# A change to a kernel

A Trainium2 kernel in Tile for eight cores. Each change is traced through the code before it is run; then its result is given, and at the end why.

## The inputs

From the reference program:

~~~python
D_MODEL = 1024
BATCH = 1
SEQ = 1024
DEPTH = 1
HEAD_DIM = 64
BLOCK_Q = 128
N_SB_HEADS = 4
DIL_PATTERNS = ((128, 1), (512, 4), (2048, 16))
N_DIL_GROUPS = len(DIL_PATTERNS)
N_DIL_HEADS = 4
N_FOX_HEADS = 4
N_DIFF_HEADS = 4
DIFF_QK_DIM = HEAD_DIM // 2
N_BRANCH = 4
BRANCH_WIDTH = 4 * HEAD_DIM
D_FF = 4 * D_MODEL
RMS_EPS = 1e-6
N_ALIBI = N_DIL_GROUPS * N_DIL_HEADS + N_DIFF_HEADS
SB_W = N_SB_HEADS * HEAD_DIM
DIL_W = N_DIL_GROUPS * N_DIL_HEADS * HEAD_DIM
FOX_W = N_FOX_HEADS * HEAD_DIM
DIFF_QK_W = N_DIFF_HEADS * 2 * DIFF_QK_DIM
DIFF_V_W = N_DIFF_HEADS * HEAD_DIM
GATE_W = N_BRANCH * D_MODEL
SPLIT_SIZES = (SB_W,) * 3 + (DIL_W,) * 3 + (FOX_W,) * 3 + (N_FOX_HEADS,) + (DIFF_QK_W, DIFF_QK_W, DIFF_V_W) + (GATE_W,)
D_IN = sum(SPLIT_SIZES)
SPLIT_OFFSETS = tuple(sum(SPLIT_SIZES[:i + 1]) for i in range(len(SPLIT_SIZES) - 1))
kernel_name = 'hybrid_gated_four_mixer_decoder'
_drawn_inputs = setup_float32
def setup_float32(seed: int = 0) -> dict:
    key = jax.random.key(0)
    ks = jax.random.split(key, 16)
    nrm = lambda k, shape, scale: jax.random.normal(k, shape, jnp.float32) * scale
    return {
        'x': nrm(ks[0], (BATCH, SEQ, D_MODEL), 1.0),
        'mix_norm_g': 1.0 + nrm(ks[1], (DEPTH, D_MODEL), 0.05),
        'w_in': nrm(ks[2], (DEPTH, D_MODEL, D_IN), D_MODEL ** -0.5),
        'b_forget': jax.random.uniform(ks[3], (DEPTH, N_FOX_HEADS), jnp.float32, 1.0, 4.0),
        'lambda_q1': nrm(ks[4], (DEPTH, DIFF_QK_DIM), 0.1),
        'lambda_k1': nrm(ks[5], (DEPTH, DIFF_QK_DIM), 0.1),
        'lambda_q2': nrm(ks[6], (DEPTH, DIFF_QK_DIM), 0.1),
        'lambda_k2': nrm(ks[7], (DEPTH, DIFF_QK_DIM), 0.1),
        'diff_norm_g': 1.0 + nrm(ks[8], (DEPTH, HEAD_DIM), 0.05),
        'w_branch': nrm(ks[9], (DEPTH, N_BRANCH, BRANCH_WIDTH, D_MODEL), BRANCH_WIDTH ** -0.5),
        'w_out': nrm(ks[10], (DEPTH, D_MODEL, D_MODEL), D_MODEL ** -0.5),
        'mlp_norm_g': 1.0 + nrm(ks[11], (DEPTH, D_MODEL), 0.05),
        'w_up': nrm(ks[12], (DEPTH, D_MODEL, D_FF), D_MODEL ** -0.5),
        'w_down': nrm(ks[13], (DEPTH, D_FF, D_MODEL), D_FF ** -0.5),
        'final_norm_g': 1.0 + nrm(ks[14], (D_MODEL,), 0.05),
    }
def setup_float32(seed=0):
    import zlib
    import numpy as np
    out = dict(_drawn_inputs(seed))
    spreads = {}
    factors = {'lambda_k1': 3.351, 'lambda_q2': 6.506, 'lambda_k2': 6.227, 'diff_norm_g': 2.957}
    for name, (base, spread) in spreads.items():
        noise = np.random.default_rng([zlib.crc32(name.encode()), seed]).standard_normal(out[name].shape)
        drawn = base * np.exp(spread * noise) if base else spread * noise
        out[name] = __import__('jax').numpy.asarray(drawn.astype(out[name].dtype))
    for name, factor in factors.items():
        out[name] = (out[name] * factor).astype(out[name].dtype)
    return out
def setup_inputs():
    return {k: jnp.asarray(v).astype(jnp.bfloat16) for k, v in setup_float32(0).items()}
~~~

## The kernel

This version passes the check below. Parts that the changes do not touch are left out, as marked.

~~~python
import numpy as np
import ml_dtypes
from concourse import mybir, bass
from concourse.replica_groups import get_dma_mask_from_physical, logical_to_physical_core_id
from concourse.libnrt import PhysicalAddress
AF = mybir.ActivationFunctionType
AL = mybir.AluOpType
AX = mybir.AxisListType
BF = mybir.dt.bfloat16
F32 = mybir.dt.float32
NEG = -1.0e30
KB = 1024
MASKS = ["Z0", "Z1", "Z2", "SC0", "Z3", "Z4", "Z5", "SC1", "TC0", "TC1", "ST0", "ST1", "SN0", "SN1",
         "D0S", "D0S_", "D0S__", "D0T", "D0T_", "D0T__", "D1Sp", "D1Sd", "D1Td", "D1Tp", "D2T", "D2S",
         "UGE", "UOX", "UXO", "MONE"]
MI = {n: i for i, n in enumerate(MASKS)}
def _bf(a):
    return np.asarray(a, dtype=np.float32).astype(ml_dtypes.bfloat16)
def _masks():
    out = np.zeros((2, 128, len(MASKS), 128), np.float32)
    a = np.arange(128)
    row, col = a[:, None], a[None, :]
    for r in range(2):
        def put(n, v):
            out[r, :, MI[n], :] = v
        def neg(ok):
            return np.where(ok, 0.0, NEG)
# ... lines 28 to 55 left out
def _pieces(v):
    v = np.asarray(v, np.float64)
    hi = v.astype(ml_dtypes.bfloat16).astype(np.float64)
    mid = (v - hi).astype(ml_dtypes.bfloat16).astype(np.float64)
    lo = (v - hi - mid).astype(ml_dtypes.bfloat16).astype(np.float64)
    return [hi, mid, lo]
# ... lines 62 to 85 left out
def _f32c():
    out = np.zeros((128, 132), np.float32)
    out[:, 0:128] = np.eye(128)
    out[0:4, 128:132] = np.triu(np.ones((4, 4)), 1)
    return out
def input_shard_spec():
    return {}
def kernel(tc, ins, outs):
    nc = tc.nc
    pe, act, dve, pool, sp = nc.tensor, nc.scalar, nc.vector, nc.gpsimd, nc.sync
    ET = mybir.EngineType
    GROUP = [list(range(8))]
# ... lines 98 to 105 left out
    DS = 32 ** -0.5
    with tc.sbuf_pool(name="cst", bufs=1) as cp, tc.sbuf_pool(name="main", bufs=1) as mp, \
            tc.psum_pool(name="ps", bufs=1) as pp:
        def bank(shape, dt=F32, name="T", tag="T"):
            return pp.tile(shape, dt, name=name, tag=tag, bufs={"T": 3, "O": 2, "gp": 1, "S": 2}[tag])
        def mt(shape, dt, name, off, bufs=1, tag=None):
            return mp.tile(shape, dt, name=name, tag=tag or name, bufs=bufs, offset=int(off * KB))
        xt = mt([128, 4, 1024], BF, "xt", 0)
        idt = cp.tile([128, 128], BF, name="idt")
        ident = idt[:]
        gT = cp.tile([128, 8], BF, name="gT")
        W = mt([128, 8, 14, 64], BF, "W", 16)
        WV = mt([128, 8, 257], BF, "WV", 30)
        WG = mt([128, 8, 768], BF, "WG", 42.25)
# ... lines 120 to 125 left out
        def xload(j):
            sp.dma_start(out=xt[:, j, :], in_=xv[bass.ds(pr, 1), j].rearrange("o i d -> (o i) d"))
        for j in range(2):
            xload(j)
        def wcol(dst, base):
            sp.dma_start(out=dst, in_=w_in[:, :, bass.ds(ph * 64 + base, 64)])
        for s, base in enumerate((512, 2304, 3584, 4356)):
# ... lines 133 to 139 left out
        QA = mt([128, 5, 512], BF, "QA", 74.25)
        SBQ = mt([64, 512], BF, "SBQ", 80.25)
        KA = mt([128, 8, 512], BF, "KA", 66.25)
        SBK = mt([64, 2, 512], BF, "SBK", 81.25)
        mk = cp.tile([128, len(MASKS), 128], BF, name="mk")
        def M(n, w=1):
            return mk[:, MI[n]:MI[n] + w, :].rearrange("p m c -> p (m c)")
# ... lines 147 to 156 left out
        bfg = cp.tile([128, 1], BF, name="bfg")
        sp.dma_start(out=bfg[:], in_=ins["b_forget"][0:1, bass.ds(ph, 1)].broadcast_to([128, 1]))
        fc = cp.tile([128, 132], F32, name="fc")
        sp.dma_start(out=fc[:], in_=c_f[:, :])
        identf, upper = fc[:, 0:128], fc[0:4, 128:132]
        ab = cp.tile([4, 2], F32, name="ab")
        sp.dma_start(out=ab[:], in_=c_ab[bass.ds(pr, 1)].rearrange("a o c -> (a o) c").broadcast_to([4, 2]))
        zero = cp.tile([128, 512], BF, name="zero")
# ... lines 165 to 167 left out
        def spin(n):
            for m in range(n):
                pe.matmul(bank([128, 512], name="spin", tag=("O", "gp")[m % 2])[:], lhsT=zero[:, 0:128], rhs=zero[:], start=True, stop=True)
        spin(14)
        mhalf = cp.tile([128, 8], F32, name="mhalf")
        pool.memset(mhalf[:], -0.5)
        warm = cp.tile([128, 1], F32, name="warm")
# ... lines 175 to 182 left out
        gF = cp.tile([128, 8], F32, name="gF")
        dve.tensor_copy(gF[:], gT[:])
        ss = cp.tile([128, 4], F32, name="ss")
        rs = cp.tile([128, 4], F32, name="rs")
        fl = cp.tile([128, 8], F32, name="fl")
        def square(t):
            sq = mt([128, 1024], BF, "sq", 120.75, bufs=2)
            act.activation(sq[:], xt[:, t, :], AF.Square, accum_out=ss[:, t:t + 1])
        def stat(t):
            dve.tensor_scalar(ss[:, t:t + 1], ss[:, t:t + 1], 1.0 / 1024, 1e-6, AL.mult, AL.add)
            pool.tensor_tensor(rs[:, t:t + 1], ss[:, t:t + 1], mhalf[:, 0:1], AL.pow)
        def scale(t):
            dve.tensor_scalar(xt[:, t, :], xt[:, t, :], rs[:, t:t + 1], None, AL.mult)
            ta = bank([128, 5, 128], BF, name="ta")
            tb = bank([128, 3, 128], BF, name="tb", tag="S")
            for k in range(8):
                pe.transpose(ta[:, k, :] if k < 5 else tb[:, k - 5, :], xt[:, t, k * 128:(k + 1) * 128], ident)
            return ta, tb
        def evac(t, tp):
            c = slice(t * 128, (t + 1) * 128)
            dve.tensor_tensor(hT[:, 0:5, c], tp[0][:], gT[:, 0:5].unsqueeze(2).broadcast_to([128, 5, 128]), AL.mult)
            for k in range(5, 8):
                act.activation(hT[:, k, c], tp[1][:, k - 5, :], AF.Copy, scale=gF[:, k:k + 1])
        def vproj(t):
            pv = bank([128, 257], name="pv", tag="O")
            for k in range(8):
                pe.matmul(pv[:], lhsT=hT[:, k, t * 128:(t + 1) * 128], rhs=WV[:, k, :],
                          start=k == 0, stop=k == 7)
            act.activation(Vt[:, t, :, 0:64], pv[:, 0:256].rearrange("p (m c) -> p m c", c=64), AF.Copy)
            act.activation(fl[:, t:t + 1], pv[:, 256:257], AF.Copy)
        tps = {}
        def khalf(ps, t0):
            c = slice(t0 * 128, t0 * 128 + 256)
            for k in range(8):
                pe.matmul(ps[:, c], lhsT=W[:, k, 2:4, :].rearrange("p s c -> p (s c)"), rhs=hT[:, k, c],
                          start=k == 0 and t0 == 0, stop=k == 7, skip_group_check=True)
# ... lines 219 to 241 left out
        def proj(slots, tag="T"):
            ps = bank([128, 512], name="pj", tag=tag)
            for k in range(8):
                pe.matmul(ps[:], lhsT=W[:, k, 2 * slots:2 * slots + 2, :].rearrange("p s c -> p (s c)"), rhs=hT[:, k, :],
                          start=k == 0, stop=k == 7)
            return ps
        def perm(ap, c):
            return ap.rearrange("p (m c) -> p c m", c=c)
        SBKf = SBK[:].rearrange("p a c -> p (a c)")
        KF = KA[:].rearrange("p s c -> p (s c)")
        spt = mt([128, 8, 512], BF, "spt", 88.75)
        def zstep(S):
            j0 = S % 4
            w = 512 - 128 * j0
            z = bank([128, 512], name="z", tag="O")
            pe.matmul(z[:, 0:w], lhsT=SBKf[:, S * 128:(S + 1) * 128], rhs=SBQ[:, j0 * 128:512], start=True, stop=True)
            s = spt[:, S, 0:w]
            act.activation(s, z[:, 0:w], AF.Softplus)
            pool.tensor_tensor(s[:, 0:128], s[:, 0:128], M(f"ST{S // 4}"), AL.mult)
        ps = kps
        act.activation(SBK[:, 0, :], ps[0:64, :], AF.Copy)
        act.activation(KA[0:64, 0, :], ps[64:128, :], AF.Copy)
        ps = proj(3, "S")
# ... lines 265 to 280 left out
        lamv = cp.tile([128, 4, 32], BF, name="lamv")
        for n, nm_ in enumerate(("lambda_q1", "lambda_k1", "lambda_q2", "lambda_k2")):
            sp.dma_start(out=lamv[:, n, :], in_=ins[nm_][0:1, :].broadcast_to([128, 32]))
        dg = cp.tile([128, 64], BF, name="dg")
        sp.dma_start(out=dg[:], in_=ins["diff_norm_g"][0:1, :].broadcast_to([128, 64]))
        g2T = cp.tile([128, 8], BF, name="g2T")
        sp.dma_start(out=g2T[:], in_=ins["mlp_norm_g"][0].rearrange("(k p) -> p k", p=128))
        xl = cp.tile([128, 1024], BF, name="xl")
        sp.dma_start(out=xl[:], in_=ins["x"][0, bass.ds(pid * 128, 128), :])
        nm = cp.tile([128, 6, 4], BF, name="nm")
        nmp = cp.tile([128, 3, 2, 2], BF, name="nmp")
        junk = cp.tile([128, 512], BF, name="junk")
        tm = cp.tile([128, 12], F32, name="tm")
        MZ = M("Z0", 8).rearrange("p (o c) -> p o c", o=2)
        def masked_max(out, scores, mask, init=3.0e38):
            n = [int(v) for v in scores.shape[1:]]
            jk = junk[:, 0:int(np.prod(n))]
            if len(n) == 2:
                jk = jk.rearrange("p (a b) -> p a b", a=n[0])
            dve.tensor_tensor_reduce(jk, scores, mask, -1.0, init, AL.add, AL.min, out)
        def maxrow(slot, tag="T"):
            mr = bank([1, 512], name="mr", tag=tag)
            for j in range(4):
                pe.matmul(mr[0:1, j * 128:(j + 1) * 128], lhsT=nm[:, slot, j:j + 1], rhs=ident, start=True, stop=True)
            return mr
        def smax_diff():
            for j in range(4):
                w = (j + 1) * 128
                m = MZ[:, :, 512 - w:512]
                for part in range(1 if j < 2 else 2):
                    tiles = [bank([128, 512], name="S", tag="S" if j in (0, 2) and part == 0 or j == 3 and part == 0 else "T") for c in range(2)]
                    for o in (range(2) if j < 2 else (part,)):
                        x0 = o * w if j < 2 else 0
                        for c in range(2):
                            rows = slice(64 * c, 64 * c + 36)
                            pe.matmul(tiles[c][:, x0:x0 + w], lhsT=QA[rows, 4, j * 128:(j + 1) * 128],
                                      rhs=KA[rows, 6 + o, 0:w], start=o == 0 or j >= 2, stop=o == 1 or j >= 2,
                                      skip_group_check=True)
                    for c in range(2):
                        t_, q_ = tm[:, 4 * c + j:4 * c + j + 1], nm[:, 1 + c, j:j + 1]
                        if j < 2:
                            masked_max(q_, tiles[c][:, 0:2 * w].rearrange("p (o c) -> p o c", o=2), m)
                        elif part == 0:
                            masked_max(t_, tiles[c][:, 0:w], m[:, 0])
                        else:
                            masked_max(q_, tiles[c][:, 0:w], m[:, 1], t_)
                    yield
        def setmax_diff():
            mrs = [maxrow(1), maxrow(2)]
            act.activation(QA[32:33, 4, :], mrs[0][0:1, :], AF.Copy)
            dve.tensor_copy(QA[96:97, 4, :], mrs[1][0:1, :])
        ps = proj(0)
        act.activation(SBQ[:], ps[0:64, :], AF.Copy, scale=0.125)
        act.activation(QA[0:64, 0, :], ps[64:128, :], AF.Copy, scale=0.125)
        ps = proj(2)
        act.activation(QA[0:64, 1, :], ps[0:64, :], AF.Copy, scale=0.125)
        dve.tensor_scalar(QA[0:32, 4, :], ps[64:96, :], DS, None, AL.mult)
        dve.tensor_scalar(QA[64:96, 4, :], ps[96:128, :], DS, None, AL.mult)
        zstep(0)
        zstep(1)
        ps = proj(4)
        dve.tensor_scalar(QA[0:64, 2, :].rearrange("p (c m) -> p c m", c=2), perm(ps[0:64, :], 2), 0.125, None, AL.mult)
        act.activation(QA[0:64, 3, :].rearrange("p (c m) -> p c m", c=8), perm(ps[64:128, :], 8), AF.Copy, scale=0.125)
        sdiff = smax_diff()
        next(sdiff)
        zstep(2)
        zstep(3)
        nbf = cp.tile([128, 1], F32, name="nbf")
        pool.tensor_scalar(nbf[:], bfg[:], -1.0, None, AL.mult)
        fsp = cp.tile([128, 8], F32, name="fsp")
        act.activation(fsp[:], fl[:], AF.Softplus, scale=-1.0, bias=nbf[:])
        ps = proj(5)
        dve.tensor_copy(KA[0:64, 4, :].rearrange("p (c m) -> p c m", c=2), perm(ps[0:64, :], 2))
        act.activation(KA[0:64, 5, :].rearrange("p (c m) -> p c m", c=8), perm(ps[64:128, :], 8), AF.Copy)
        next(sdiff)
        zstep(4)
        zstep(5)
        next(sdiff)
        ftp = bank([4, 2, 128], F32, name="ftp", tag="gp")
        for o in range(2):
            pe.matmul(ftp[:, o, :], lhsT=fsp[:, 4 * o:4 * o + 4], rhs=identf, start=True, stop=True)
        fo = cp.tile([4, 2, 128], F32, name="fo")
        fg = cp.tile([4, 128], F32, name="fg")
        fcum = cp.tile([4, 128], F32, name="fcum")
        fone = cp.tile([4, 128], F32, name="fone")
        pool.memset(fone[:], 1.0)
        dve.tensor_copy(fo[:], ftp[:])
        pool.tensor_tensor(fg[:], fo[:, 0, :], fo[:, 1, :], AL.add)
        dve.tensor_tensor_scan(fcum[:], fone[:], fg[:], 0.0, AL.mult, AL.add)
        ps = proj(6)
        VT = mt([128, 512], BF, "VT", 96.75)
        act.activation(VT[0:64, :].rearrange("p (c m) -> p c m", c=2), perm(ps[0:64, :], 2), AF.Copy)
        act.activation(VT[64:128, :].rearrange("p (c m) -> p c m", c=8), perm(ps[64:128, :], 8), AF.Copy)
        next(sdiff)
        zstep(6)
        zstep(7)
        foff = cp.tile([4, 1], F32, name="foff")
        cn = cp.tile([4, 2, 128], F32, name="cn")
        pc = cp.tile([4, 3, 2, 128], BF, name="pc")
        def cumulate():
            fof = bank([4, 1], name="fof")
            pe.matmul(fof[:], lhsT=upper, rhs=fcum[:, 127:128], start=True, stop=True)
            dve.tensor_copy(foff[:], fof[:])
            dve.tensor_scalar(fcum[:], fcum[:], foff[:], None, AL.add)
            for o in range(2):
                dve.scalar_tensor_tensor(cn[:, o, :], fo[:, 1 - o, :], ab[:, o:o + 1], fcum[:], AL.mult, AL.add)
            yield
            for n in range(3):
                act.activation(pc[:, n], cn[:], AF.Copy)
                if n < 2:
                    pool.tensor_tensor(cn[:], cn[:], pc[:, n], AL.subtract)
                for o in range(2):
                    sp.dma_start(out=KA[65 + n:66 + n, 2 * o, :].rearrange("p (j c) -> p j c", c=128), in_=pc[:, n, o, :])
                yield
        sp2 = mt([128, 768], BF, "sp2", 108.75)
        off2 = (None, 0, 384, 640)
        for j in range(1, 4):
            w = 512 - 128 * j
            pool.tensor_tensor(sp2[:, off2[j]:off2[j] + w], spt[:, j, 0:w], spt[:, 4 + j, 0:w], AL.add)
        wo = mt([128, 8, 1024], BF, "wo", 126.75)
        wov = ins["w_out"][0].rearrange("(k p) d -> p k d", p=128)
        sp.dma_start(out=wo[:, 0:4], in_=wov[:, 0:4])
        mrow = cp.tile([1, 512], F32, name="mrow")
        Y = mt([128, 4, 4, 64], BF, "Y", 118.75)
        rec = cp.tile([128, 4, 4], F32, name="rec")
        G = mt([128, 8, 6, 64], BF, "G", 102.75)
        def smax_dense(slot, ks):
            for j in range(4):
                w = (j + 1) * 128
                m = MZ[:, :, 512 - w:512]
                S = None
                for o in range(2):
                    if S is None or j >= 2:
                        S, c = bank([128, 512], name="S", tag="S"), 0
                    k0 = (ks + 2 * o) * 512
                    pe.matmul(S[:, c:c + w], lhsT=QA[0:71, slot, j * 128:(j + 1) * 128], rhs=KF[0:71, k0:k0 + w],
                              start=c == 0, stop=o == 1 or j >= 2, skip_group_check=True)
                    c += w
                    if j < 2:
                        if o == 1:
                            masked_max(nm[:, slot, j:j + 1], S[:, 0:c].rearrange("p (o c) -> p o c", o=2), m)
                    elif o == 0:
                        masked_max(tm[:, 8 + j:9 + j], S[:, 0:w], m[:, 0])
                    else:
                        masked_max(nm[:, slot, j:j + 1], S[:, 0:w], m[:, 1], tm[:, 8 + j:9 + j])
                    if j >= 2 or o == 1:
                        yield
        def setmax(slot):
            mr = maxrow(slot)
            act.activation(QA[64:65, slot, :], mr[0:1, :], AF.Copy)
        def smax_dil():
            for j in range(4):
                S = bank([128, 512], name="S", tag="S")
                f0 = 0 if j else 64
                view = S[:, 0:384].rearrange("p (o c) -> p o c", o=2)[:, :, f0:192]
                keys = KA[0:71, 1:4:2, :][:, :, max(0, 128 * j - 64):128 * j + 128]
                mask = M("D0S", 3).rearrange("p (o c) -> p o c", o=2)[:, :, f0:192]
                pe.matmul(view, lhsT=QA[0:71, 1, j * 128:(j + 1) * 128], rhs=keys, start=True, stop=False,
                          skip_group_check=True)
                pe.matmul(S[:, 384:512], lhsT=QA[0:71, 3, j * 128:(j + 1) * 128],
                          rhs=KA[0:71, 5, j * 128:(j + 1) * 128], start=False, stop=True, skip_group_check=True)
                masked_max(nm[:, 3, j:j + 1], view, mask)
                masked_max(nm[:, 5, j:j + 1], S[:, 384:512], M("D2S"))
                yield
                c, b = j // 2, j % 2
                w = (b + 1) * 128
                S = bank([128, 512], name="S", tag="S")
                pe.matmul(S[:, 0:w], lhsT=QA[0:71, 2, j * 128:(j + 1) * 128],
                          rhs=KA[0:71, 4, c * 256:c * 256 + w], start=True, stop=True)
                masked_max(nm[:, 4, j:j + 1], S[:, 0:w], M("D1Sp", 2)[:, 256 - w:256])
                yield
        def setmax_dil():
            m0, m1, m2 = maxrow(3), maxrow(4, "S"), maxrow(5, "S")
            act.activation(mrow[:], m0[0:1, :], AF.Copy)
            dve.tensor_tensor(mrow[:].rearrange("o (m c) -> o m c", c=2), mrow[:].rearrange("o (m c) -> o m c", c=2),
                              m1[0:1, :].rearrange("o (c m) -> o m c", c=2), AL.min)
            dve.tensor_tensor(mrow[:].rearrange("o (m c) -> o m c", c=8), mrow[:].rearrange("o (m c) -> o m c", c=8),
                              m2[0:1, :].rearrange("o (c m) -> o m c", c=8), AL.min)
            dve.tensor_copy(QA[64:65, 1, :], mrow[:])
            act.activation(QA[64:65, 2, :].rearrange("o (c m) -> o c m", c=2), perm(mrow[:], 2), AF.Copy)
            dve.tensor_copy(QA[64:65, 3, :].rearrange("o (c m) -> o c m", c=8), perm(mrow[:], 8))
        def newP():
            return mt([128, 512], BF, "PT", 96.75, bufs=6)
        def pv_dense(O, P, S, mix, n):
            j0 = S % 4
            for j in range(j0, 4):
                pe.matmul(O[:, j, 0:n], lhsT=P[:, (j - j0) * 128:(j - j0 + 1) * 128], rhs=Vt[:, S, mix, 0:n],
                          start=S == 0 and j == j0, stop=False, skip_group_check=True)
        pend = []
        def drain(n):
            while len(pend) > n:
                pend.pop(0)()
        def pipelined(order, score, value, done=None, lag=3):
            for S in order:
                P = score(S)
                pend.append(lambda S=S, P=P: value(S, P))
                if S == order[-1] and done is not None:
                    pend.append(done)
                drain(lag)
                yield
        def attn_dense(slot, ks, mix, O, done):
            def score(S):
                j0 = S % 4
                w = 512 - 128 * j0
                T = bank([128, 512])
                pe.matmul(T[:, 0:w], lhsT=KA[0:71, ks + 2 * (S // 4), j0 * 128:(j0 + 1) * 128],
                          rhs=QA[0:71, slot, j0 * 128:512], start=True, stop=False)
                pe.matmul(T[:, 0:128], lhsT=ident, rhs=M(f"TC{S // 4}"), start=False, stop=True)
                P = newP()
                act.activation(P[:, 0:w], T[:, 0:w], AF.Exp)
                return P
            return pipelined(range(8), score, lambda S, P: pv_dense(O(), P, S, mix, 65), done)
        def attn_diff(Os, done):
            def score(S):
                j0 = S % 4
                w = 512 - 128 * j0
                Ts = [bank([128, 512]) for c in range(2)]
                for c in range(2):
                    rows = slice(64 * c, 64 * c + 36)
                    pe.matmul(Ts[c][:, 0:w], lhsT=KA[rows, 6 + S // 4, j0 * 128:(j0 + 1) * 128],
                              rhs=QA[rows, 4, j0 * 128:512], start=True, stop=False)
                Ps = []
                for c in range(2):
                    pe.matmul(Ts[c][:, 0:128], lhsT=ident, rhs=M(f"TC{S // 4}"), start=False, stop=True)
                    P = newP()
                    act.activation(P[:, 0:w], Ts[c][:, 0:w], AF.Exp)
                    Ps.append(P)
                return Ps
            def value(S, Ps):
                for c in range(2):
                    pv_dense(Os[c](), Ps[c], S, 3, 65)
            return pipelined(range(8), score, value, done, 2)
        def attn_sb(O, done):
            def score(S):
                j0 = S % 4
                w = 512 - 128 * j0
                T = bank([128, 512])
                pe.matmul(T[:, 0:w], lhsT=SBKf[:, S * 128:(S + 1) * 128], rhs=SBQ[:, j0 * 128:512], start=True, stop=False)
                pe.matmul(T[:, 0:128], lhsT=ident, rhs=M(f"SN{S // 4}"), start=False, stop=False)
                o = S // 4
                for o2 in range(2):
                    tri = "UGE" if o2 == o else "UXO" if o == 0 else "UOX"
                    pe.matmul(T[:, 0:w], lhsT=M(tri), rhs=spt[:, 4 * o2 + j0, 0:w], start=False, stop=j0 == 3 and o2 == 1)
                for j2 in range(j0 + 1, 4):
                    w2 = 512 - 128 * j2
                    pe.matmul(T[:, (j2 - j0) * 128:w], lhsT=M("MONE"), rhs=sp2[:, off2[j2]:off2[j2] + w2],
                              start=False, stop=j2 == 3)
                P = newP()
                act.activation(P[:, 0:w], T[:, 0:w], AF.Exp)
                return P
            return pipelined((0, 4, 1, 5, 2, 6, 3, 7), score, lambda S, P: pv_dense(O(), P, S, 0, 64), done)
        def attn_dil(OD, done):
            def score0(S):
                j0, o = S % 4, S // 4
                w = 192 if j0 < 3 else 128
                T = bank([128, 512])
                pe.matmul(T[:, 0:w], lhsT=KA[0:71, 1 + 2 * o, j0 * 128:(j0 + 1) * 128],
                          rhs=QA[0:71, 1, j0 * 128:j0 * 128 + w], start=True, stop=True)
                dve.tensor_tensor(T[:, 0:w], T[:, 0:w], M("D0T", 3)[:, o * 192:o * 192 + w], AL.add)
                P = newP()
                act.activation(P[:, 0:w], T[:, 0:w], AF.Exp)
                return P
            def score1(b):
                w = 256 if b % 2 == 0 else 128
                T = bank([128, 512])
                pe.matmul(T[:, 0:w], lhsT=KA[0:71, 4, b * 128:(b + 1) * 128], rhs=QA[0:71, 2, b * 128:b * 128 + w],
                          start=True, stop=False, skip_group_check=True)
                pe.matmul(T[:, 256:384], lhsT=KA[0:71, 5, b * 128:(b + 1) * 128], rhs=QA[0:71, 3, b * 128:(b + 1) * 128],
                          start=False, stop=True, skip_group_check=True)
                P = newP()
                dst, src, cap = P[:, 0:384], T[:, 0:384], M("D1Td", 3)
                if w == 128:
                    dst, src = (v[:, 0:512].rearrange("p (a c) -> p a c", a=2)[:, :, 0:128] for v in (P, T))
                    cap = mk[:, MI["D1Td"]:MI["D1Td"] + 3:2, :]
                dve.tensor_tensor(src, src, cap, AL.add)
                act.activation(dst, src, AF.Exp)
                return P
            def value(s, P):
                D = OD()
                if s < 8:
                    j0 = s % 4
                    w = 192 if j0 < 3 else 128
                    pe.matmul(D[0:65, j0 * 128:j0 * 128 + w], lhsT=Vt[:, s, 1, 0:65], rhs=P[:, 0:w],
                              start=s == 0, stop=False, skip_group_check=True)
                    return
                b = s - 8
                c, mb = b // 2, b % 2
                w = 256 if mb == 0 else 128
                od1 = D[0:65, :].rearrange("v (m c) -> v c m", c=2)
                od2 = D[0:65, :].rearrange("v (m c) -> v c m", c=8)
                pe.matmul(od1[:, c, mb * 128:mb * 128 + w], lhsT=V12[:, 0, b, 0:65], rhs=P[:, 0:w],
                          start=False, stop=False, skip_group_check=True)
                pe.matmul(od2[:, 2 * b:2 * b + 2, :], lhsT=V12[:, 1, b, 0:65], rhs=P[:, 256:384],
                          start=False, stop=b == 3, skip_group_check=True)
            return pipelined(range(12), lambda s: score0(s) if s < 8 else score1(s - 8), value, done)
        def gates():
            for d in range(6):
                gp = bank([128, 512], name="gate", tag="O" if d == 1 else "gp")
                for k in range(8):
                    pe.matmul(gp[:], lhsT=WG[:, k, d * 128:(d + 1) * 128], rhs=hT[:, k, :], start=k == 0, stop=k == 7)
                    if k == 7:
                        act.activation(G[:, :, d, :], gp[:].rearrange("p (s i) -> p s i", s=8), AF.Tanh, scale=0.5)
                    if k % 2 == 1:
                        yield
        gate = gates()
        class Lazy:
            def __init__(self, shape, name, tag="O"):
                self.a, self.t = (shape, name, tag), None
            def __call__(self):
                if self.t is None:
                    self.t = bank(self.a[0], name=self.a[1], tag=self.a[2])
                return self.t
        def fill(n):
            for _ in range(n):
                next(gate, None)
        def run(main, sides, fills):
            for n, _ in enumerate(main):
                fill(int(fills[n]))
                for side in sides:
                    next(side, None)
            for side in sides:
                for _ in side:
                    pass
        def bc(ap):
            return ap.unsqueeze(2).broadcast_to([128, 4, 64])
        def smax_then_set(slot, ks):
            yield
            yield from smax_dense(slot, ks)
            setmax(slot)
            yield
        cum = cumulate()
        fill(1)
        next(cum)
        next(sdiff)
        next(cum)
        fill(1)
        next(sdiff)
        fill(3)
        for _ in cum:
            pass
        sp.dma_start(out=wo[:, 4:8], in_=wov[:, 4:8])
        wbr = mt([128, 2, 4, 1024], BF, "wbr", 142.75)
        wbv = ins["w_branch"][0].rearrange("(t u) (h c) d -> u c t h d", t=2, h=4)
        for u in range(2):
            for t in range(2):
                sp.dma_start(out=wbr[u * 64:(u + 1) * 64, t], in_=wbv[u, :, t])
        g3 = cp.tile([128, 1024], BF, name="g3")
        sp.dma_start(out=g3[:], in_=ins["final_norm_g"].rearrange("(o d) -> o d", o=1).broadcast_to([128, 1024]))
        wupv = ins["w_up"][0].rearrange("(k p) (f c) -> f p k c", p=128, c=512)
        wdnv = ins["w_down"][0].rearrange("(f q p) d -> f p q d", p=128, q=4)
        wup, wdn = [None] * 8, [None] * 8
        for f, off in ((5, 158.75), (6, 166.75), (0, 0), (1, 8), (2, 16), (3, 24), (4, 58.25)):
            wup[f] = mt([128, 8, 512], BF, f"wup{f}", off)
            sp.dma_start(out=wup[f][:], in_=wupv[f])
        vtp = bank([128, 4, 128], BF, name="vtp")
        for b in range(4):
            pe.transpose(vtp[:, b, :], VT[:, b * 128:(b + 1) * 128], ident)
        setmax_diff()
        act.activation(V12[:, 0, :, 0:64], vtp[:, :, 0:64], AF.Copy)
        act.activation(V12[:, 1, :, 0:64], vtp[:, :, 64:128], AF.Copy)
        fill(2)
        lp = cp.tile([128, 2, 32], F32, name="lp")
        pool.tensor_tensor(lp[:], lamv[:, 0:4:2, :], lamv[:, 1:4:2, :], AL.mult)
        ls = cp.tile([128, 2], F32, name="ls")
        dve.tensor_reduce(ls[:], lp[:], AX.X, AL.add)
        le = cp.tile([128, 2], F32, name="le")
        act.activation(le[:], ls[:], AF.Exp)
        nlam = cp.tile([128, 1], F32, name="nlam")
        pool.tensor_tensor(nlam[:], le[:, 1:2], le[:, 0:1], AL.subtract)
        pool.tensor_scalar(nlam[:], nlam[:], -0.2, None, AL.add)
        dg8 = cp.tile([128, 64], F32, name="dg8")
        pool.tensor_scalar(dg8[:], dg[:], 0.8, None, AL.mult)
        df = cp.tile([128, 4, 64], F32, name="df")
        df2 = cp.tile([128, 4, 64], F32, name="df2")
        dss = cp.tile([128, 4], F32, name="dss")
        O1 = Lazy([128, 4, 66], "O1")
        O2 = Lazy([128, 4, 66], "O2")
        OF = Lazy([128, 4, 66], "OF")
        OD = Lazy([66, 512], "OD", "gp")
        OS = Lazy([128, 4, 66], "OS")
        def done1():
            dve.reciprocal(rec[:, 0, :], O1()[:, :, 64])
            dve.tensor_tensor(df[:], O1()[:, :, 0:64], bc(rec[:, 0, :]), AL.mult)
        def done2():
            dve.reciprocal(rec[:, 1, :], O2()[:, :, 64])
            dve.tensor_scalar(rec[:, 1, :], rec[:, 1, :], nlam[:], None, AL.mult)
            dve.tensor_tensor(df2[:], O2()[:, :, 0:64], bc(rec[:, 1, :]), AL.mult)
        def diff_tail():
            dve.tensor_tensor(df[:], df[:], df2[:], AL.add)
            yield
            pool.tensor_tensor(df2[:], df[:], df[:], AL.mult)
            yield
            dve.tensor_reduce(dss[:], df2[:], AX.X, AL.add)
            dve.tensor_scalar(dss[:], dss[:], 1.0 / 64, 1e-6, AL.mult, AL.add)
            pool.tensor_tensor(dss[:], dss[:], mhalf[:, 0:4], AL.pow)
            yield
            dve.tensor_tensor(df[:], df[:], bc(dss[:]), AL.mult)
            yield
            dve.tensor_tensor(Y[:, :, 3, :], df[:], dg8[:].unsqueeze(1).broadcast_to([128, 4, 64]), AL.mult)
        def donef():
            dve.reciprocal(rec[:, 3, :], OF()[:, :, 64])
            dve.tensor_tensor(Y[:, :, 2, :], OF()[:, :, 0:64], bc(rec[:, 3, :]), AL.mult)
        odS = mt([65, 512], F32, "odS", 120.75)
        def doned():
            dve.tensor_copy(odS[:], OD()[0:65, :])
        def done12():
            done1()
            done2()
        run(attn_diff([O1, O2], done12), [smax_then_set(0, 0)], "11111111")
        fill(1)
        run(attn_dense(0, 0, 2, OF, donef), [smax_dil()], "11111111")
        fill(24)
        GR = mt([128, 8, 6, 64], BF, "GR", 110.75)
        with tc.collective(replica_groups=GROUP, shared_outs=[GR[:]], sems=1, stream="gate") as cc:
            inc = cc.remote_dma_broadcast_einops(GR[:], G[:], remote_sem=cc.sems[0], rearrange="R p S d i -> S p R d i")
            cc.wait_inc(cc.sems[0], inc, acquire=[GR[:]])
        G2 = mt([128, 8, 2, 64], BF, "G2", 42.25)
        GR2 = mt([128, 8, 2, 64], BF, "GR2", 116.75)
        def last_gates():
            for d in range(2):
                gp = bank([128, 512], name="gate", tag=("S", "T")[d])
                for k in range(8):
                    pe.matmul(gp[:], lhsT=WG2[:, k, d * 128:(d + 1) * 128], rhs=hT[:, k, :], start=k == 0, stop=k == 7)
                    if k == 7:
                        act.activation(G2[:, :, d, :], gp[:].rearrange("p (s i) -> p s i", s=8), AF.Tanh, scale=0.5)
                    if k % 2 == 1:
                        yield
        last = last_gates()
        yp = {}
        ysT = mt([128, 8, 2, 64], BF, "ysT", 122.75)
        def ytrans(t):
            yp[t] = bank([128, 512], BF, name="yp", tag="S")
            for j in range(4):
                pe.transpose(yp[t][:, j * 128:(j + 1) * 128], Y[:, j, 2 * t:2 * t + 2, :].rearrange("p u c -> p (u c)"), ident)
            dve.tensor_copy(ysT[:, :, t, :], yp[t][:].rearrange("p (s i) -> p s i", s=8))
        sb, dil, dtail = attn_sb(OS, None), attn_dil(OD, doned), diff_tail()
# ... lines 717 to 725 left out
        next(last)
        ot = bank([128, 4, 66], name="ot", tag="gp")
        for j in range(4):
            pe.transpose(ot[:, j, 0:65], odS[:, j * 128:(j + 1) * 128], identf[0:65, 0:65])
        dve.reciprocal(rec[:, 2, :], ot[:, :, 64])
        dve.tensor_tensor(Y[:, :, 1, :], ot[:, :, 0:64], bc(rec[:, 2, :]), AL.mult)
        drain(0)
        act.activation(Y[:, :, 0, :], OS()[:, :, 0:64], AF.Copy)
        next(last)
        ytrans(0)
# ... lines 736 to 741 left out
        spin(2)
        with tc.collective(replica_groups=GROUP, shared_outs=[GR2[:]], sems=1, stream="gate") as cc:
            inc = cc.remote_dma_broadcast_einops(GR2[:], G2[:], remote_sem=cc.sems[0], rearrange="R p S d i -> S p R d i")
            cc.wait_inc(cc.sems[0], inc, acquire=[GR2[:]])
        wup[7] = mt([128, 8, 512], BF, "wup7", 34.25)
        for f, off in ((0, 42.25), (1, 88.75), (2, 50.25), (3, 66.25), (4, 74.25), (5, 142.75), (6, 150.75), (7, 126.75)):
            wdn[f] = mt([128, 4, 1024], BF, f"wdn{f}", off)
            sp.dma_start(out=wdn[f][:], in_=wdnv[f])
            if f == 0:
                sp.dma_start(out=wup[7][:], in_=wupv[7])
        mT = [bank([128, 4, 128], name="mT", tag="S") for _ in range(2)]
        mS = mt([128, 8, 128], BF, "mS", 122.75)
        def branch(t, d0, nd, outs_):
            for d in range(nd):
                for h in range(4):
                    for u in range(2):
                        c = (d0 + d) * 128
                        o, first = outs_[u]
                        pe.matmul(o[:, :, d, :], lhsT=wbr[u * 64:(u + 1) * 64, t, h, c:c + 128],
                                  rhs=yr[u * 64:(u + 1) * 64, t, 2 * h:2 * h + 2, :],
                                  start=first and h == 0 and d == 0, stop=h == 3, skip_group_check=True)
        def gating(gate_, o, nd):
            gb = mt([128, 2, nd * 64], BF, f"gb{nd}", 96.75 if nd == 4 else 100.75, bufs=4)
            dve.scalar_tensor_tensor(gb[:], gate_.rearrange("p r d i -> p r (d i)"), 1.0,
                                     o.rearrange("p r d i -> p r (d i)"), AL.add, AL.mult)
            return gb
        def fold(n, d0, nd, gb, first):
            half, dd = d0 // 4, d0 % 4
            for r in range(2):
                pe.matmul(mT[half][:, dd:dd + nd, r:128:2], lhsT=ident, rhs=gb[:, r],
                          start=first and r == 0, stop=n == 3, skip_group_check=True)
            if n == 3:
                act.activation(mS[:, d0:d0 + nd, :], mT[half][:, dd:dd + nd, :], AF.Copy, scale=0.5)
        bA = [bank([128, 2, 4, 64], name="bp", tag="O" if n == 3 else "T") for n in range(4)]
        bB = [bank([128, 2, 2, 2, 64], name="bq", tag=("gp", "O")[u]) for u in range(2)]
        branch(0, 0, 4, [(bA[0], True), (bA[1], True)])
        gA = [gating(GR[:, 2 * n:2 * n + 2, 0:4, :], bA[n][:], 4) for n in range(2)]
        branch(1, 0, 4, [(bA[2], True), (bA[3], True)])
        gA += [gating(GR[:, 2 * n:2 * n + 2, 0:4, :], bA[n][:], 4) for n in range(2, 4)]
        for t in range(2):
            branch(t, 4, 2, [(bB[u][:, t], t == 0) for u in range(2)])
        bC = [bank([128, 2, 2, 2, 64], name="bq", tag="T") for u in range(2)]
        for t in range(2):
            branch(t, 6, 2, [(bC[u][:, t], t == 0) for u in range(2)])
        gB = [gating(GR[:, 2 * n:2 * n + 2, 4:6, :], bB[n % 2][:, n // 2], 2) for n in range(4)]
        for n in range(4):
            fold(n, 0, 4, gA[n], n == 0)
        for n in range(4):
            fold(n, 4, 2, gB[n], n == 0)
        gC = [gating(GR2[:, 2 * n:2 * n + 2, :, :], bC[n % 2][:, n // 2], 2) for n in range(4)]
        xo = [bank([128, 512], name="xo", tag=tg) for tg in ("T", "O")]
        def wout(half, ks):
            for k in ks:
                pe.matmul(xo[half][:], lhsT=mS[:, k, :], rhs=wo[:, k, half * 512:(half + 1) * 512],
                          start=k == 0, stop=k == 7)
        x1b = mt([128, 1024], BF, "x1b", 118.75)
        x1 = mt([128, 1024], F32, "x1", 110.75)
        h2T = mt([128, 8, 128], BF, "h2T", 120.75)
        st = cp.tile([128, 8], F32, name="st")
        scr = mt([128, 1024], BF, "scr", 100.75)
        def resid(half):
            c = slice(half * 512, half * 512 + 512)
            dve.tensor_tensor(x1b[:, c], xo[half][:], xl[:, c], AL.add)
        hps = {}
        def flip(half):
            hps[half] = hp = bank([128, 4, 128], BF, name="hp", tag=("gp", "S")[half])
            for k in range(4):
                pe.transpose(hp[:, k, :], x1b[:, (half * 4 + k) * 128:(half * 4 + k + 1) * 128], ident)
        def h2(half):
            k4 = slice(half * 4, half * 4 + 4)
            dve.tensor_tensor(h2T[:, k4, :], hps[half][:], g2T[:, k4].unsqueeze(2).broadcast_to([128, 4, 128]), AL.mult)
        ups = {}
        def up(f, ks):
            if f not in ups:
                ups[f] = bank([128, 4, 128], name="ups")
            for q in range(4):
                for k in ks:
                    pe.matmul(ups[f][:, q, :], lhsT=wup[f][:, k, q * 128:(q + 1) * 128], rhs=h2T[:, k, :],
                              start=k == 0 and q == 0, stop=k == 7 and q == 3, skip_group_check=True)
        wout(0, range(6))
        for n in range(4):
            fold(n, 6, 2, gC[n], False)
        wout(1, range(2))
        wout(0, range(6, 8))
# ... lines 826 to 834 left out
        up(1, range(4))
        for half in range(2):
            c = slice(half * 512, half * 512 + 512)
            dve.tensor_tensor(x1[:, c], xo[half][:], xl[:, c], AL.add)
            act.activation(scr[:, c], x1[:, c], AF.Square, accum_out=st[:, half:half + 1])
        dve.tensor_tensor(st[:, 2:3], st[:, 0:1], st[:, 1:2], AL.add)
        dve.tensor_scalar(st[:, 2:3], st[:, 2:3], 1.0 / 1024, 1e-6, AL.mult, AL.add)
        dve.reciprocal(st[:, 3:4], st[:, 2:3])
        aT = mt([128, 8, 4, 128], BF, "aT", 102.75)
        for f in range(8):
            up(f, range(4, 8) if f < 2 else range(8))
            rl = mt([128, 4, 128], BF, "rl", 98.75, bufs=2)
            act.activation(rl[:], ups[f][:], AF.Relu)
            dve.tensor_tensor(aT[:, f], rl[:], rl[:], AL.mult)
        chunks = [slice(0, 512), slice(512, 768), slice(768, 896), slice(896, 1024)]
        dn = [bank([128, c.stop - c.start], name="dn", tag=tg) for c, tg in zip(chunks, ("gp", "O", "O", "T"))]
        of = mt([128, 1024], BF, "of", 118.75, tag="x1b")
        og = mt([128, 8, 1024], BF, "og", 0)
        rso = cp.tile([128, 1], F32, name="rso")
        rsg = cp.tile([128, 8], F32, name="rsg")
        def down(n):
            c = chunks[n]
            for f in range(8):
                for q in range(4):
                    pe.matmul(dn[n][:], lhsT=aT[:, f, q, :], rhs=wdn[f][:, q, c],
                              start=f == 0 and q == 0, stop=f == 7 and q == 3)
            dve.scalar_tensor_tensor(x1[:, c], dn[n][:], st[:, 3:4], x1[:, c], AL.mult, AL.add)
            if n < 3:
                act.activation(scr[:, c], x1[:, c], AF.Square, accum_out=st[:, 4 + n:5 + n])
            else:
                dve.tensor_tensor_reduce(scr[:, c], x1[:, c], x1[:, c], 1.0 / 1024, st[:, 1:2], AL.mult, AL.add, st[:, 2:3])
            dve.tensor_tensor(of[:, c], x1[:, c], g3[:, c], AL.mult)
        with tc.collective(replica_groups=GROUP, shared_outs=[og[:], rsg[:]], sems=5) as cc:
            def arms():
                for arm in tc.SwitchCoreId([ET.Pool], n=512):
                    rank = arm.logical % 8
                    root = logical_to_physical_core_id(arm.logical - rank, arm.node_id_4)
                    pa = PhysicalAddress.from_phys(root, node_id=arm.node_id_4)
                    yield arm, rank, root, dict(pid=pa.pnc, routing_id=pa.rid,
                                                dma_engine_mask=get_dma_mask_from_physical(int(arm) % 128, root))
            for n in range(3):
                down(n)
            for arm, rank, root, to in arms():
                for n in range(3):
                    cc.remote_dma(og[:, rank, chunks[n]], of[:, chunks[n]], remote_sem=cc.sems[n], **to)
            dve.tensor_reduce(st[:, 0:1], st[:, 4:7], AX.X, AL.add)
            dve.tensor_scalar(st[:, 1:2], st[:, 0:1], 1.0 / 1024, 1e-6, AL.mult, AL.add)
            down(3)
            pool.tensor_tensor(rso[:], st[:, 2:3], mhalf[:, 0:1], AL.pow)
            for arm, rank, root, to in arms():
                cc.remote_dma(og[:, rank, chunks[3]], of[:, chunks[3]], remote_sem=cc.sems[3], **to)
# ... lines 886 to 902 left out
~~~

## The check

Each version is built for the chip and then run in the instruction-level simulator with its race detector on. The run must end, and the outputs must be finite and agree with the reference within bounds. A version can fail by a data race, a semaphore race, a deadlock, NaN or inf, wrong values, a read of memory that it has not written, or a refusal by the build. The simulator fills memory that was never written with NaN and refuses most reads of bytes that still belong to an earlier tile. Tile gives a tile its slot at its first write; tiles of one tag take their slots in the order in which the code first writes them, while other ready work may be reordered; a deadlock over slots is found when the kernel is built. The race detector takes semaphore waits and drains, with what follows from them, as order. Queue order serves between TensorE's matmuls and transposes, except in the row-tile case below; on another engine it does not order a compute instruction's write after an earlier compute instruction's read, whatever the distance. It also counts as data races, when nothing orders them, two engines on one PSUM bank and 32-partition quadrant, reads included; two matmuls from different row tiles of one tiling mode into one bank and quadrant; and two Pool instructions in which different Q7 cores both read or both write the same 16 partitions, the cores being counted from each operand's start partition. A wait on an engine's compute instruction covers its earlier compute instructions. Most reads of SBUF or PSUM bytes last written under another tensor's name are refused, padding included.

## Change 1, to the kernel above

~~~diff
--- before.py
+++ after.py
@@ -397,6 +397,10 @@
         for j in range(1, 4):
             w = 512 - 128 * j
             pool.tensor_tensor(sp2[:, off2[j]:off2[j] + w], spt[:, j, 0:w], spt[:, 4 + j, 0:w], AL.add)
+        for j in (2, 1):
+            nxt = sp2[:, off2[j + 1]:off2[j + 1] + 384 - 128 * j]
+            dst = sp2[:, off2[j] + 128:off2[j] + 512 - 128 * j]
+            pool.tensor_tensor(dst, dst, nxt, AL.add)
         wo = mt([128, 8, 1024], BF, "wo", 126.75)
         wov = ins["w_out"][0].rearrange("(k p) d -> p k d", p=128)
         sp.dma_start(out=wo[:, 0:4], in_=wov[:, 0:4])
@@ -521,10 +525,9 @@
                 for o2 in range(2):
                     tri = "UGE" if o2 == o else "UXO" if o == 0 else "UOX"
                     pe.matmul(T[:, 0:w], lhsT=M(tri), rhs=spt[:, 4 * o2 + j0, 0:w], start=False, stop=j0 == 3 and o2 == 1)
-                for j2 in range(j0 + 1, 4):
-                    w2 = 512 - 128 * j2
-                    pe.matmul(T[:, (j2 - j0) * 128:w], lhsT=M("MONE"), rhs=sp2[:, off2[j2]:off2[j2] + w2],
-                              start=False, stop=j2 == 3)
+                if j0 < 3:
+                    pe.matmul(T[:, 128:w], lhsT=M("MONE"), rhs=sp2[:, off2[j0 + 1]:off2[j0 + 1] + w - 128],
+                              start=False, stop=True)
                 P = newP()
                 act.activation(P[:, 0:w], T[:, 0:w], AF.Exp)
                 return P
@@ -533,7 +536,7 @@
             def score0(S):
                 j0, o = S % 4, S // 4
                 w = 192 if j0 < 3 else 128
-                T = bank([128, 512])
+                T = bank([128, 512], tag="ST"[S % 2])
                 pe.matmul(T[:, 0:w], lhsT=KA[0:71, 1 + 2 * o, j0 * 128:(j0 + 1) * 128],
                           rhs=QA[0:71, 1, j0 * 128:j0 * 128 + w], start=True, stop=True)
                 dve.tensor_tensor(T[:, 0:w], T[:, 0:w], M("D0T", 3)[:, o * 192:o * 192 + w], AL.add)
@@ -542,7 +545,7 @@
                 return P
             def score1(b):
                 w = 256 if b % 2 == 0 else 128
-                T = bank([128, 512])
+                T = bank([128, 512], tag="ST"[b % 2])
                 pe.matmul(T[:, 0:w], lhsT=KA[0:71, 4, b * 128:(b + 1) * 128], rhs=QA[0:71, 2, b * 128:b * 128 + w],
                           start=True, stop=False, skip_group_check=True)
                 pe.matmul(T[:, 256:384], lhsT=KA[0:71, 5, b * 128:(b + 1) * 128], rhs=QA[0:71, 3, b * 128:(b + 1) * 128],
@@ -575,7 +578,7 @@
             return pipelined(range(12), lambda s: score0(s) if s < 8 else score1(s - 8), value, done)
         def gates():
             for d in range(6):
-                gp = bank([128, 512], name="gate", tag="O" if d == 1 else "gp")
+                gp = bank([128, 512], name="gate", tag="O" if d in (1, 5) else "gp")
                 for k in range(8):
                     pe.matmul(gp[:], lhsT=WG[:, k, d * 128:(d + 1) * 128], rhs=hT[:, k, :], start=k == 0, stop=k == 7)
                     if k == 7:
@@ -595,9 +598,9 @@
                 next(gate, None)
         def run(main, sides, fills):
             for n, _ in enumerate(main):
-                fill(int(fills[n]))
                 for side in sides:
                     next(side, None)
+                fill(int(fills[n]))
             for side in sides:
                 for _ in side:
                     pass
@@ -635,10 +638,11 @@
         vtp = bank([128, 4, 128], BF, name="vtp")
         for b in range(4):
             pe.transpose(vtp[:, b, :], VT[:, b * 128:(b + 1) * 128], ident)
+        fill(3)
         setmax_diff()
         act.activation(V12[:, 0, :, 0:64], vtp[:, :, 0:64], AF.Copy)
         act.activation(V12[:, 1, :, 0:64], vtp[:, :, 64:128], AF.Copy)
-        fill(2)
+        fill(1)
         lp = cp.tile([128, 2, 32], F32, name="lp")
         pool.tensor_tensor(lp[:], lamv[:, 0:4:2, :], lamv[:, 1:4:2, :], AL.mult)
         ls = cp.tile([128, 2], F32, name="ls")
@@ -687,8 +691,7 @@
             done1()
             done2()
         run(attn_diff([O1, O2], done12), [smax_then_set(0, 0)], "11111111")
-        fill(1)
-        run(attn_dense(0, 0, 2, OF, donef), [smax_dil()], "11111111")
+        run(attn_dense(0, 0, 2, OF, donef), [smax_dil()], "11111110")
         fill(24)
         GR = mt([128, 8, 6, 64], BF, "GR", 110.75)
         with tc.collective(replica_groups=GROUP, shared_outs=[GR[:]], sems=1, stream="gate") as cc:
@@ -698,7 +701,7 @@
         GR2 = mt([128, 8, 2, 64], BF, "GR2", 116.75)
         def last_gates():
             for d in range(2):
-                gp = bank([128, 512], name="gate", tag=("S", "T")[d])
+                gp = bank([128, 512], name="gate", tag=("O", "T")[d])
                 for k in range(8):
                     pe.matmul(gp[:], lhsT=WG2[:, k, d * 128:(d + 1) * 128], rhs=hT[:, k, :], start=k == 0, stop=k == 7)
                     if k == 7:
@@ -771,7 +774,8 @@
                 pe.matmul(mT[half][:, dd:dd + nd, r:128:2], lhsT=ident, rhs=gb[:, r],
                           start=first and r == 0, stop=n == 3, skip_group_check=True)
             if n == 3:
-                act.activation(mS[:, d0:d0 + nd, :], mT[half][:, dd:dd + nd, :], AF.Copy, scale=0.5)
+                for e in range(0, nd, 2):
+                    act.activation(mS[:, d0 + e:d0 + e + 2, :], mT[half][:, dd + e:dd + e + 2, :], AF.Copy, scale=0.5)
         bA = [bank([128, 2, 4, 64], name="bp", tag="O" if n == 3 else "T") for n in range(4)]
         bB = [bank([128, 2, 2, 2, 64], name="bq", tag=("gp", "O")[u]) for u in range(2)]
         branch(0, 0, 4, [(bA[0], True), (bA[1], True)])
~~~

### Trace

1. The hunks, in order.
 - sp2: two added Pool adds, for j=2 then j=1, make sp2 a suffix sum in place.
 - attn_sb: the j2 loop of MONE matmuls becomes one matmul reading sp2 segment j0+1, with `stop=True`.
 - score0 and score1: T moves from tag "T" to "S" or "T" by parity.
 - gates: d=5 moves from "gp" to "O".
 - run: the sides step before the fill.
 - fills around setmax_diff: 0 then 2 becomes 3 then 1; `fill(1)` before attn_dense goes; the last fill of attn_dense becomes 0.
 - last_gates: d=0 moves from "S" to "O".
 - fold: the evacuation is split in pairs of d.

2. Suffix sum indices. off2 = (None, 0, 384, 640); widths are 384, 256, 128, total 768.
 - j=2: nxt = sp2[640:640+128], dst = sp2[384+128:384+256] = [512:640]. Width 128 on both.
 - j=1: nxt = sp2[384:384+256], dst = sp2[128:384]. Width 256 on both.
 - Segment j covers query columns from 128j on; segment j+1 begins at column 128 of it. After j=2, segment 2 holds s2 plus s3 shifted; after j=1, segment 1 holds s1+s2+s3. Correct order.

3. Does one matmul equal the old loop? For j0=0 the old one added MONE times segment 1 to T[128:512], segment 2 to T[256:512], segment 3 to T[384:512]. The new one has w=512, rhs sp2[0:384], out T[128:512]. For j0=1: w=384, rhs sp2[384:384+256], out T[128:384]. For j0=2: w=256, rhs sp2[640:768], out T[128:256]. j0=3 has none, and its tri matmul at o2=1 has stop. Equal apart from bf16 rounding.

4. Does that rounding matter? Each sum of two or three softplus totals is rounded to bf16, relative up to 2^-8 per rounding. A pair of rows sums to perhaps 1.4, so the partial sum of three pairs is about 4, with rounding error up to about 0.016, random over 128 rows: roughly 0.1 in an exponent that is already near minus hundreds for distant blocks. Query columns with a nonzero MONE contribution sit behind at least 256 softplus terms of about 0.7, so exp is negligible. Does not reach the output.

5. Ordering of the in-place adds. dst and its in0 are the same bytes, element for element, so one instruction reads ahead of its write. nxt is disjoint from dst. The j=1 add reads [512:640] written by j=2, on the same partitions and the same cores; Tile tracks the RAW and adds its semaphore. The operands all start at partition 0, so core k stays on 16k..16k+15. SBUF bf16 on Pool is legal. sp2 readers follow in code order and get waits. Closed.

6. Slots for dilated scores. Tag "S" has 2 slots, "T" 3. During attn_dil the lines that drive it are partly left out (717 to 725), with `sb, dil, dtail` and `last` interleaved. S users before include smax tiles and m1 and m2 of setmax_dil (in an omitted call, presumably); yp tiles in ytrans, then mT, come after. A score T is released after the Exp, which depends on nothing from a later tile, so each S slot returns soon. Score0 with S odd uses "T", even "S": "ST"[0]="S". Data read in w=128, `for v in (P, T)`, works whatever the tag.

7. Tag "O" slots: 2. Walk the first writes. vproj and zstep tiles are released by evacuation. Gate d=1 uses "O"; d=5 now uses "O"; OD uses "gp"; O1, O2, OF, OS use "O". Gate steps number 6×4 = 24 yields; each next runs two matmuls. When does each gate tile open and close? Tile d is allocated at step 4d+1; its activation comes at k=7, before the fourth yield, so it closes at step 4d+4. Tile d=1 covers steps 5 to 8; d=5 steps 21 to 24.

8. Count the steps.
 - Before cum: fill(1)=1, fill(1)=2, fill(3)=5.
 - Around setmax_diff: fill(3)=8, fill(1)=9. So d=1 opens at step 5 and closes at 8, before O1 and O2.
 - attn_diff: 8 fills, 10 to 17.
 - attn_dense with "11111110": 7 fills, 18 to 24.
 So the gates finish within trip 6 (0-based) of attn_dense, and fill(24) does nothing. Old count: 5+2+8+1+8=24 as well, which agrees.

9. Is d=5 able to get an "O" slot while O1, O2 and OF are about? Step 21 falls at attn_dense trip 3 (18 at trip 0, 21 at trip 3). O1 and O2 are first written when attn_diff drains past lag 2. After attn_diff's last trip, pend keeps up to two entries: value(7) and done12 (order: trip 7 appends value 7 and done, then drain(2) leaves those two). attn_dense trip 0: score(0), append, drain(3): three entries, none popped. Trip 1: four entries, pops value(7) of diff. Trip 2: pops done12. Trip 3: pops value(0) of dense, which first writes OF. That happens inside next(main), before trip 3's fill. OF takes the slot of O1 after done12's readers. Then at trip 3's fill gate 5 first writes and takes O2's slot, since done12 already sits earlier in the code. Gate 5 is closed at step 24 in trip 6. Both O slots are held by tiles whose readers do not wait on a third O tile: OF needs P tiles and Vt; gate 5 needs hT and WG. No cycle.

10. Then what follows on "O"? OS first writes when attn_sb's value runs, after donef, with gate 5 released. OS takes gate 5's slot or OF's. last_gates d=0 now takes "O". If d=0 opens while OF is still open: pend after attn_dense holds three: trip 7 appends value 7 and donef, drain(3) leaves value 6, value 7, donef. These are drained by the next pipelined generators. fill(24) no longer emits. `next(last)` may run in the omitted lines. Suppose `last` d=0 opened first, while OF is still undrained: slots are OF and last0. Then OS needs a slot: OF released by donef, earlier in pend than any OS value. last0 closes after four nexts. As pend is FIFO, donef is coded before OS's first write. If last0 opens after OS, the slots are OS and last0. After that no third O tile comes until bA[3] and bB[1], which follow `drain(0)` and OS's evacuation.

11. Does last d=0 close before bA needs its slot? `next(last)` twice appears after the omitted lines, and G2's broadcast follows. `last` has 8 yields; d=1 uses "T". G2 must be complete for the collective; how the omitted lines spread it cannot be read, but in the passing code the same nexts complete it. The tag alone changed, and the d=0 tile's reader is its own activation. Could a d=0 wait delay OS into a cycle? PE order is the code order: last0's matmuls wait for OF's or gate 5's release. If last0 opened while both OF and OS are live, a third O tile would be needed; but OF's donef precedes OS. Hence at most two live. Closed.

12. gp occupancy. gate d=4 uses steps 17 to 20, closing in attn_dense trip 2; OD is first written from attn_dil's value, later. Gate 0, 2, 3, 4 each close before the next opens. ftp, earlier, uses gp: gate 0 opens after `dve.tensor_copy(fo[:], ftp[:])`. Closed.

13. The run reorder. Sides now step before the fill. smax tiles on "S" are evacuated in their own step, except S opened at j<2 with o=0, which continues without a yield. setmax(0) uses maxrow on tag "T" during attn_diff. smax_then_set makes: yield, six or so yields of smax (j=0,1 one each, j=2,3 two each: 6), then setmax at next 8, then yield. Trip 7's side step runs setmax: 1 yield + 6 yields = seven nexts on trips 0 to 6, the eighth on trip 7 runs setmax. QA[64:65,0] is written before attn_dense score(0). Same number as before.

14. smax_dil has 8 yields over 8 trips of attn_dense; all done at trip 7. Fill order does not affect its data.

15. T occupancy at setmax_diff. vtp is a "T" tile held from its transposes to the two V12 activations, coded after setmax_diff's two maxrow "T" tiles. That is three T tiles, at limit 3. The added fill(3) uses gate d=1 on "O" only: steps 6, 7, 8, already open at step 5. Its activation at step 8 is on ACT before the setmax activation; no T. fill(1) opens gate 2 on gp after gate 0 closed at step 4. Closed.

16. Gate 1 at step 5: the "O" slots were zstep tiles, evacuated by Softplus. Unchanged.

17. S tags later: last0 left "S", so ytrans and scores share it. yp at ytrans(0) waits for a score's Exp, coded earlier. Do dilated scores on S clash with setmax_dil's m1, m2? Those are read by dve tensor_tensor lines coded right after, before any dil score needing QA[64:65,1..3]. setmax_dil writing after the scores could not be right in the passing code either, since QA row 64 is read by them. Closed.

18. fold split. nd=4, e=0,2; nd=2, e=0. Regions mS[d0+e:d0+e+2] and mT[half][dd+e:dd+e+2]. For d0=4: dd=0; d0=6: dd=2, width 2, in range 4. ACT reads after all PE writes; the mT half 1 bank is later written by fold(.,6,..) after ACT's read, tracked by bank. Coverage complete. The readers wout k wait on the overlapping pieces. Closed.

19. PSUM accumulation in attn_sb: first matmul start=True over T[:,0:w], the rest start=False. T[128:w] is accumulated with bits set, and `stop` has no effect on the chip as the Trainium skill's PSUM page states. The tri matmul for j0<3 has stop=False, then the MONE matmul, which writes columns 128:w, has `stop=True`. In the old code the j2=3 matmul, which wrote only the last 128 columns, was the one with `stop=True`, and Exp read columns 0:128 too, in a version that passes the check. In the new code the matmul with `stop=True` writes at least those last 128 columns. Closed.

20. Weighing. The riskiest access is gate 5's first write to an "O" slot in attn_dense trip 3; the fill moved after the main step puts done12 and OF's first write ahead of it, which closes it. Next is last0 on "O" beside OS, its exact place in omitted lines; the FIFO pend bounds it to two live tiles unless an omitted line opens another. No fault follows from the printed lines. The forecast is a pass, with the residue in those omitted lines.

Verdict before the run: it passes the check (chance of passing: 83 in 100).

### Result

The version passed the check.

## Why change 1 passed

A near version deadlocked:

~~~text
concourse.bass_interp.DeadlockException: Deadlock detected!
Tile gate_3875 (needed by I-3876, InstMatmult from kernel.py::583) is waiting for a slot of tag 'O' of pool 'ps' (bufs=2); all of that tag's slots are held by O1_3750, O2_3755.
If the tiles on a line above must be live at the same time, raise bufs= for their tag or give some of them another tag.
Core 0, ins I-3877, InstMatmult from kernel.py::583 deadlocked waiting for instruction I-3876, InstMatmult from kernel.py::583 to start in instruction I-3877
Core 0, ins I-3879, InstMatmult from kernel.py::490 deadlocked waiting for instruction I-3877, InstMatmult from kernel.py::583 to start in instruction I-3879
[cut]
~~~

From that version to this one:

~~~diff
--- before.py
+++ after.py
@@ -579,5 +579,5 @@
         def gates():
             for d in range(6):
-                gp = bank([128, 512], name="gate", tag="O" if d in (1, 4) else "gp")
+                gp = bank([128, 512], name="gate", tag="O" if d in (1, 5) else "gp")
                 for k in range(8):
                     pe.matmul(gp[:], lhsT=WG[:, k, d * 128:(d + 1) * 128], rhs=hT[:, k, :], start=k == 0, stop=k == 7)
~~~

The easiest place to break is the second gate tile on tag "O", which has 2 slots.

Each gate yields 4 times, so d=4 covers gate steps 17 to 20 and d=5 covers 21 to 24. Fills before `attn_diff` total 1+1+3+3+1 = 9. Its eight trips take steps 10 to 17, and `attn_dense` begins at step 18.

With `(1, 4)`, gate 4 opens at step 17, after the main step of `attn_diff`'s last trip. Lag 2 then leaves `value(7)` and `done12` in `pend`. O1 and O2 are still live, and their last matmuls and readers come later in the code. That fits the message: `gate_3875` waits for tag 'O', "held by O1_3750, O2_3755". The later matmuls wait in turn on that matmul's start. The cut lines likely lead back to the pending `value(7)`.

With `d in (1, 5)`, gate 5 opens at step 21, in `attn_dense` trip 3. Trip 1 has popped `value(7)` and trip 2 `done12`, so both slots can be released. OF takes one in trip 3 and gate 5 the other, with no third tile needed.

The deciding rule, from the message and the slot allocator: where PE order is the code order, as here, a tile whose first write on PE needs a slot must not precede, in code, the PE work that frees it.

On a chip. No chip run of this version is shown, and a pass in the simulator leaves that open.

The trace in hindsight. The forecast was right. Step 9 decided it, with step 8's count: step 21 in trip 3, after `done12`.

Step 10 is false in "no third O tile comes until bA[3] and bB[1]": `spin(2)` comes earlier, and its m=0 matmul takes tag "O". It follows `drain(0)` and OS's read, so it does no harm.

Step 20 is false in "the fill moved after the main step puts done12" ahead: trip 2 already pops `done12`, so a fill before trip 3's main step would also follow it. In `for n, _ in enumerate(main):` the main step runs before the loop body, so the old fill already followed it: the change moved the fill only past the side steps, and OF's first write precedes gate 5's in either order.

Step 4's size estimate is a guess; its 256 terms ignore the diagonal tile multiplied by the ST mask, whose contents are left out. Steps 6, 10, 11 and 17 lean on left-out lines. The pass settles those doubts for the build and the simulator.

To carry over. When a generator's tile moves to a tag with few slots, count the yields to find the trip in which it opens, then check that the pending queue has by then issued the last writes and reads of enough of the tiles holding that tag's slots to leave one free.
